# Reordering of the Vector engine's closing work in each layer: direct expert-row additions relative to the block sums taken from PSUM

A Trainium2 kernel in raw Bass, reviewed for correctness before it was run.

## The reference

~~~python
import jax
import jax.numpy as jnp
from jax import lax
import numpy as np
D_MODEL = 2048
BATCH = 1
SEQ = 256
DEPTH = 2
D_MIX = D_MODEL
ATTN_HEAD_DIM = 64
ATTN_Q_HEADS = (D_MIX // 2) // ATTN_HEAD_DIM
ATTN_KV_HEADS = ATTN_Q_HEADS // 8
ATTN_Q_WIDTH = ATTN_Q_HEADS * ATTN_HEAD_DIM
ATTN_KV_WIDTH = ATTN_KV_HEADS * ATTN_HEAD_DIM
WINDOW = 128
ATTN_BLOCK = WINDOW
ROPE_THETA = 10000.0
HGRN_HEAD_DIM = 128
HGRN_HEADS = (D_MIX // 4) // HGRN_HEAD_DIM
HGRN_WIDTH = HGRN_HEADS * HGRN_HEAD_DIM
MLSTM_HEAD_DIM = 128
MLSTM_HEADS = (D_MIX // 4) // MLSTM_HEAD_DIM
MLSTM_WIDTH = MLSTM_HEADS * MLSTM_HEAD_DIM
MLSTM_CONV = 4
CHUNK = 64
IN_SIZES = (ATTN_Q_WIDTH, ATTN_KV_WIDTH, ATTN_KV_WIDTH,
            HGRN_WIDTH, HGRN_WIDTH, HGRN_WIDTH, HGRN_WIDTH,
            2 * MLSTM_WIDTH, MLSTM_WIDTH, MLSTM_WIDTH, MLSTM_HEADS, MLSTM_HEADS)
IN_DIM = sum(IN_SIZES)
MIX_OUT = ATTN_Q_WIDTH + HGRN_WIDTH + MLSTM_WIDTH
PEER_HEADS = 8
PEER_NKEYS = 128
PEER_EXPERTS = PEER_NKEYS * PEER_NKEYS
PEER_TOPK = 16
PEER_KEY_DIM = 256
PEER_TOKEN_BLOCK = 128
NORM_EPS = 1e-6
NEG_BIG = -1e30
TINY = 1e-30
kernel_name = "hymba_hgrn2_mlstm_swa_peer_trunk"
def rms_norm(x, g):
    xf = x.astype(jnp.float32)
    y = xf * lax.rsqrt(jnp.mean(xf * xf, axis=-1, keepdims=True) + NORM_EPS)
    return (y * g.astype(jnp.float32)).astype(x.dtype)
def split_cols(t, sizes):
    return jnp.split(t, np.cumsum(sizes)[:-1].tolist(), axis=-1)
def rotary(x, pos):
    half = x.shape[-1] // 2
    inv = ROPE_THETA ** (-jnp.arange(half, dtype=jnp.float32) / half)
    ang = pos.astype(jnp.float32)[:, None] * inv[None, :]
    cos = jnp.cos(ang)[None, :, None, :]
    sin = jnp.sin(ang)[None, :, None, :]
    xf = x.astype(jnp.float32)
    x1, x2 = xf[..., :half], xf[..., half:]
    return jnp.concatenate([x1 * cos - x2 * sin, x2 * cos + x1 * sin], axis=-1).astype(x.dtype)
def causal_depthwise_conv(x, w):
    k_width, s = w.shape[0], x.shape[1]
    xp = jnp.pad(x, ((0, 0), (k_width - 1, 0), (0, 0)))
    return sum(xp[:, j:j + s] * w[j] for j in range(k_width))
def to_chunks(t, c):
    b, s, h = t.shape[:3]
    t = t.reshape((b, s // c, c, h) + t.shape[3:])
    return jnp.moveaxis(t, (1, 3), (0, 2))
def from_chunks(t):
    t = jnp.moveaxis(t, (0, 2), (1, 3))
    b, n, c, h, d = t.shape
    return t.reshape(b, n * c, h, d)
def sliding_window_attention(q, k, v, sinks):
    b, s, hq, dh = q.shape
    hkv = k.shape[2]
    g = hq // hkv
    w = ATTN_BLOCK
    n = s // w
    qb = q.reshape(b, n, w, hkv, g, dh)
    def band(t):
        tb = t.reshape(b, n, w, hkv, dh)
        prev = jnp.pad(tb, ((0, 0), (1, 0), (0, 0), (0, 0), (0, 0)))[:, :-1]
        return jnp.concatenate([prev, tb], axis=2)
    kb, vb = band(k), band(v)
    logits = jnp.einsum('bnqhgd,bnkhd->bnhgqk', qb, kb).astype(jnp.float32) * (dh ** -0.5)
    qi = jnp.arange(w)[:, None]
    kj = jnp.arange(2 * w)[None, :]
    rel = qi + w - kj
    blk = jnp.arange(n)[:, None, None]
    valid = (rel >= 0) & (rel < WINDOW) & (blk * w - w + kj >= 0)
    logits = jnp.where(valid[None, :, None, None], logits, NEG_BIG)
    sink = jnp.broadcast_to(sinks.astype(jnp.float32).reshape(1, 1, hkv, g, 1, 1),
                            logits.shape[:-1] + (1,))
    probs = jax.nn.softmax(jnp.concatenate([logits, sink], axis=-1), axis=-1)[..., :-1]
    out = jnp.einsum('bnhgqk,bnkhd->bnqhgd', probs.astype(v.dtype), vb)
    return out.reshape(b, s, hq * dh)
def hgrn2_chunkwise(q, k, v, log_f):
    b, s, h, dk = q.shape
    dv = v.shape[-1]
    qc, kc, vc, ac = (to_chunks(t.astype(jnp.float32), CHUNK) for t in (q, k, v, log_f))
    causal = jnp.tril(jnp.ones((CHUNK, CHUNK), dtype=bool))[:, :, None]
    def step(state, inp):
        qi, ki, vi, ai = inp
        cum = jnp.cumsum(ai, axis=2)
        o_inter = jnp.einsum('bhtk,bhkv->bhtv', qi * jnp.exp(cum), state)
        rel = jnp.where(causal, cum[:, :, :, None, :] - cum[:, :, None, :, :], NEG_BIG)
        scores = jnp.einsum('bhtk,bhsk,bhtsk->bhts', qi, ki, jnp.exp(rel))
        o_intra = jnp.einsum('bhts,bhsv->bhtv', scores, vi)
        last = cum[:, :, -1]
        k_dec = ki * jnp.exp(last[:, :, None, :] - cum)
        state = jnp.exp(last)[..., None] * state + jnp.einsum('bhsk,bhsv->bhkv', k_dec, vi)
        return state, o_inter + o_intra
    init = jnp.zeros((b, h, dk, dv), jnp.float32)
    _, out = lax.scan(step, init, (qc, kc, vc, ac))
    return from_chunks(out)
def mlstm_chunkwise(q, k, v, i_pre, log_f):
    b, s, h, dk = q.shape
    dv = v.shape[-1]
    qc, kc, vc, ic, fc = (to_chunks(t.astype(jnp.float32), CHUNK) for t in (q, k, v, i_pre, log_f))
    causal = jnp.tril(jnp.ones((CHUNK, CHUNK), dtype=bool))
    def step(carry, inp):
        c_st, n_st, m = carry
        qi, ki, vi, ii, fi = inp
        cum = jnp.cumsum(fi, axis=-1)
        log_d = jnp.where(causal, cum[..., :, None] - cum[..., None, :] + ii[..., None, :], NEG_BIG)
        log_inter = cum + m[..., None]
        m_t = jnp.maximum(jnp.max(log_d, axis=-1), log_inter)
        w_intra = jnp.exp(log_d - m_t[..., None])
        w_inter = jnp.exp(log_inter - m_t)
        qk = jnp.einsum('bhtd,bhsd->bhts', qi, ki) * w_intra
        num = jnp.einsum('bhts,bhsv->bhtv', qk, vi) \
            + w_inter[..., None] * jnp.einsum('bhtd,bhdv->bhtv', qi, c_st)
        den = jnp.sum(qk, axis=-1) + w_inter * jnp.einsum('bhtd,bhd->bht', qi, n_st)
        h_out = num / jnp.maximum(jnp.abs(den), jnp.exp(-m_t))[..., None]
        last = cum[..., -1]
        log_w = last[..., None] - cum + ii
        m_new = jnp.maximum(last + m, jnp.max(log_w, axis=-1))
        w_s = jnp.exp(log_w - m_new[..., None])
        decay = jnp.exp(last + m - m_new)
        c_new = decay[..., None, None] * c_st + jnp.einsum('bhs,bhsd,bhsv->bhdv', w_s, ki, vi)
        n_new = decay[..., None] * n_st + jnp.einsum('bhs,bhsd->bhd', w_s, ki)
        return (c_new, n_new, m_new), h_out
    init = (jnp.zeros((b, h, dk, dv), jnp.float32), jnp.zeros((b, h, dk), jnp.float32),
            jnp.zeros((b, h), jnp.float32))
    _, out = lax.scan(step, init, (qc, kc, vc, ic, fc))
    return from_chunks(out)
def hybrid_mixer(h, w_in, w_out, sinks, lower_bound, hgrn_gain, conv_w, i_bias, f_bias):
    b, s, _ = h.shape
    pos = jnp.arange(s)
    (qa, ka, va, qh, fh, ih, gh, qkm, vm, om, im, fm) = split_cols(h @ w_in, IN_SIZES)
    qa = rotary(qa.reshape(b, s, ATTN_Q_HEADS, ATTN_HEAD_DIM), pos)
    ka = rotary(ka.reshape(b, s, ATTN_KV_HEADS, ATTN_HEAD_DIM), pos)
    va = va.reshape(b, s, ATTN_KV_HEADS, ATTN_HEAD_DIM)
    y_attn = sliding_window_attention(qa, ka, va, sinks)
    hs = (b, s, HGRN_HEADS, HGRN_HEAD_DIM)
    fz = fh.astype(jnp.float32)
    lb = lower_bound.astype(jnp.float32)
    f_gate = lb + (1.0 - lb) * jax.nn.sigmoid(fz)
    log_f = jnp.log(jnp.maximum(f_gate, TINY))
    k_h = (1.0 - lb) * jax.nn.sigmoid(-fz)
    o_h = hgrn2_chunkwise(jax.nn.silu(qh).reshape(hs), k_h.reshape(hs), ih.reshape(hs), log_f.reshape(hs))
    y_hgrn = rms_norm(o_h.astype(h.dtype), hgrn_gain.reshape(HGRN_HEADS, HGRN_HEAD_DIM))
    y_hgrn = y_hgrn.reshape(b, s, HGRN_WIDTH) * jax.nn.silu(gh)
    qk = jax.nn.silu(causal_depthwise_conv(qkm, conv_w))
    qm, km = jnp.split(qk, 2, axis=-1)
    ms = (b, s, MLSTM_HEADS, MLSTM_HEAD_DIM)
    o_m = mlstm_chunkwise(qm.reshape(ms), (km * MLSTM_HEAD_DIM ** -0.5).reshape(ms), vm.reshape(ms),
                          im + i_bias, jax.nn.log_sigmoid((fm + f_bias).astype(jnp.float32)))
    y_mlstm = jax.nn.sigmoid(om) * o_m.reshape(b, s, MLSTM_WIDTH).astype(h.dtype)
    y = jnp.concatenate([y_attn, y_hgrn, y_mlstm], axis=-1)
    return y @ w_out
def peer_ffn(x, w_query, sub_keys, expert_u, expert_v):
    b, s, d = x.shape
    xt = x.reshape(-1, d)
    t = xt.shape[0]
    q = (xt @ w_query).reshape(t, PEER_HEADS, 2, PEER_KEY_DIM // 2)
    s1 = jnp.einsum('thd,hnd->thn', q[:, :, 0], sub_keys[0]).astype(jnp.float32)
    s2 = jnp.einsum('thd,hnd->thn', q[:, :, 1], sub_keys[1]).astype(jnp.float32)
    v1, i1 = lax.top_k(s1, PEER_TOPK)
    v2, i2 = lax.top_k(s2, PEER_TOPK)
    cand = (v1[..., :, None] + v2[..., None, :]).reshape(t, PEER_HEADS, PEER_TOPK * PEER_TOPK)
    cidx = (i1[..., :, None] * PEER_NKEYS + i2[..., None, :]).reshape(t, PEER_HEADS, PEER_TOPK * PEER_TOPK)
    top_s, sel = lax.top_k(cand, PEER_TOPK)
    idx = jnp.take_along_axis(cidx, sel, axis=-1)
    gate = jax.nn.softmax(top_s, axis=-1)
    def block(args):
        xb, ib, gb = args
        pre = jnp.einsum('td,thkd->thk', xb, expert_u[ib])
        act = jax.nn.gelu(pre.astype(jnp.float32), approximate=False) * gb
        return jnp.einsum('thk,thkd->td', act.astype(xb.dtype), expert_v[ib])
    nb = t // PEER_TOKEN_BLOCK
    out = lax.map(block, (xt.reshape(nb, PEER_TOKEN_BLOCK, d),
                          idx.reshape(nb, PEER_TOKEN_BLOCK, PEER_HEADS, PEER_TOPK),
                          gate.reshape(nb, PEER_TOKEN_BLOCK, PEER_HEADS, PEER_TOPK)))
    return out.reshape(b, s, d)
def setup_inputs(seed: int = 0) -> dict:
    key = jax.random.key(seed)
    ks = jax.random.split(key, 17)
    def nrm(k, shape, scale):
        return jax.random.normal(k, shape, jnp.float32) * scale
    return {
        'x': nrm(ks[0], (BATCH, SEQ, D_MODEL), 1.0),
        'norm_mix': 1.0 + nrm(ks[1], (DEPTH, D_MODEL), 0.02),
        'w_in': nrm(ks[2], (DEPTH, D_MODEL, IN_DIM), D_MODEL ** -0.5),
        'w_out': nrm(ks[3], (DEPTH, MIX_OUT, D_MODEL), MIX_OUT ** -0.5),
        'attn_sinks': nrm(ks[4], (DEPTH, ATTN_Q_HEADS), 0.5),
        'hgrn_lb_logits': nrm(ks[5], (DEPTH, HGRN_WIDTH), 0.5),
        'hgrn_out_norm': 1.0 + nrm(ks[6], (DEPTH, HGRN_WIDTH), 0.02),
        'mlstm_conv': nrm(ks[7], (DEPTH, MLSTM_CONV, 2 * MLSTM_WIDTH), MLSTM_CONV ** -0.5),
        'mlstm_i_bias': nrm(ks[8], (DEPTH, MLSTM_HEADS), 0.1),
        'mlstm_f_bias': jnp.linspace(3.0, 6.0, MLSTM_HEADS, dtype=jnp.float32)[None, :]
                        + nrm(ks[9], (DEPTH, MLSTM_HEADS), 0.1),
        'norm_ffn': 1.0 + nrm(ks[10], (DEPTH, D_MODEL), 0.02),
        'peer_query': nrm(ks[11], (DEPTH, D_MODEL, PEER_HEADS * PEER_KEY_DIM), D_MODEL ** -0.5),
        'peer_sub_keys': nrm(ks[12], (DEPTH, 2, PEER_HEADS, PEER_NKEYS, PEER_KEY_DIM // 2),
                             (PEER_KEY_DIM // 2) ** -0.5),
        'peer_u': nrm(ks[13], (DEPTH, PEER_EXPERTS, D_MODEL), D_MODEL ** -0.5),
        'peer_v': nrm(ks[14], (DEPTH, PEER_EXPERTS, D_MODEL), PEER_TOPK ** -0.5),
        'norm_final': 1.0 + nrm(ks[15], (D_MODEL,), 0.02),
    }
def reference(x, norm_mix, w_in, w_out, attn_sinks, hgrn_lb_logits, hgrn_out_norm, mlstm_conv,
              mlstm_i_bias, mlstm_f_bias, norm_ffn, peer_query, peer_sub_keys, peer_u, peer_v,
              norm_final):
    p = jax.nn.softmax(hgrn_lb_logits.astype(jnp.float32), axis=0)
    lower_bounds = jnp.cumsum(p, axis=0) - p[0:1]
    for l in range(DEPTH):
        h = rms_norm(x, norm_mix[l])
        x = x + hybrid_mixer(h, w_in[l], w_out[l], attn_sinks[l], lower_bounds[l], hgrn_out_norm[l],
                             mlstm_conv[l], mlstm_i_bias[l], mlstm_f_bias[l])
        h = rms_norm(x, norm_ffn[l])
        x = x + peer_ffn(h, peer_query[l], peer_sub_keys[l], peer_u[l], peer_v[l])
    return rms_norm(x, norm_final)
_drawn_inputs = setup_inputs
def setup_inputs(seed=0):
    import zlib
    import numpy as np
    out = dict(_drawn_inputs(seed))
    spreads = {}
    factors = {'attn_sinks': 4.618,
     'hgrn_out_norm': 3.004,
     'mlstm_i_bias': 22.761,
     'norm_final': 7.534,
     'norm_ffn': 2.808}
    for name, (base, spread) in spreads.items():
        noise = np.random.default_rng([zlib.crc32(name.encode()), seed]).standard_normal(out[name].shape)
        drawn = base * np.exp(spread * noise) if base else spread * noise
        out[name] = jnp.asarray(drawn.astype(out[name].dtype))
    for name, factor in factors.items():
        out[name] = (out[name] * factor).astype(out[name].dtype)
    return out
~~~

## The kernel before

This version passed the check below.

Parts that the change does not touch are left out, as marked.

~~~python
from contextlib import ExitStack
import numpy as np
import concourse.bass as bass
from concourse import mybir
ALU = mybir.AluOpType
ACT = mybir.ActivationFunctionType
F32 = mybir.dt.float32
F32R = mybir.dt.float32r
U32 = mybir.dt.uint32
I32 = mybir.dt.int32
AX_X = mybir.AxisListType.X
P = 128
SEQ, D, DEPTH = 256, 2048, 2
NB = SEQ // P
NC = D // P
EPS, NEG, TINY = 1e-6, -1e30, 1e-30
DH, NQ, NKV = 64, 16, 2
NH = 4
CONV = 4
HEADS, NKEYS, TOPK = 8, 128, 16
EXPERTS = NKEYS * NKEYS
FLOOR = 2.0 ** -60
COLS = dict(qa=0, ka=1024, va=1152, qh=1280, fh=1792, ih=2304, gh=2816, qkm=3328, vm=4352, om=4864, gates=5376)
SLABS = [("fh", COLS["fh"], 512), ("qh", COLS["qh"], 512), ("kv", COLS["ka"], 256 + 2 * NH), ("qa0", 0, 512),
         ("qa1", 512, 512), ("qkm0", COLS["qkm"], 512), ("qkm1", COLS["qkm"] + 512, 512),
         ("ih", COLS["ih"], 512), ("vm", COLS["vm"], 512), ("gh", COLS["gh"], 512), ("om", COLS["om"], 512)]
NS = len(SLABS)
KV = [name for name, _, _ in SLABS].index("kv")
NO = D // 512
QC = NC // 4
IN_PIECES, PIECES = 4 * NS, 4 * (NS + NO)
RAWS, HIS, LOS = 2, 3, 2
QP = 4
QPIECES = HEADS // 2 * QP
QTAKES = HEADS // 2
LEVELS = [64, 32, 16, 8, 4, 2, 1]
NL = len(LEVELS)
LEVEL_STEP = [9] + [10 + i for i in range(1, NL + 1)]
BATCHES = [(1, 0, 4), (1, 4, 4), (1, 8, 4), (1, 12, 4), (0, 0, 8), (0, 8, 8)]
NBATCH = len(BATCHES)
GROUPS = HEADS * NB
RING = 4
VECTOR_ROWS = TOPK // 2
U_ROWS = GROUPS * TOPK + VECTOR_ROWS
V_ROWS = GROUPS * TOPK - VECTOR_ROWS
U_TURNS, V_TURNS = U_ROWS // RING - 1, V_ROWS // RING
LAST_V = (GROUPS - 1) * TOPK
CONST = {}
# ... lines 49 to 53 left out
NCONST = _at
KEPT = P + TOPK
# ... lines 56 to 82 left out
def trunk(nc, x, norm_mix, w_in, w_out, attn_sinks, hgrn_lb_logits, hgrn_out_norm, mlstm_conv, mlstm_i_bias,
          mlstm_f_bias, norm_ffn, peer_query, peer_sub_keys, peer_u, peer_v, norm_final, consts, out):
    with ExitStack() as ctx:
        def sb(name, shape, dt=F32):
            return ctx.enter_context(nc.sbuf_tensor(name, shape, dt))
        def signal(name, per_layer, start=0):
            return Signal(ctx.enter_context(nc.semaphore(name)), per_layer, start)
# ... lines 90 to 99 left out
        PS = ctx.enter_context(nc.psum_tensor("PS", [P, 8, 512], F32))
# ... lines 101 to 390 left out
        def _(pe):
# ... lines 392 to 431 left out
            for l in range(DEPTH):
# ... lines 433 to 437 left out
                def level(i):
# ... lines 439 to 448 left out
                    else:
# ... lines 450 to 452 left out
                        L = LEVELS[i]
# ... lines 454 to 1098 left out
        def _(dve):
# ... lines 1100 to 1177 left out
            for l in range(DEPTH):
# ... lines 1179 to 1215 left out
                def difference(i):
                    w = wts[i % 2]
                    if i < NL:
                        L = LEVELS[i]
# ... lines 1220 to 1226 left out
                def weigh(i):
# ... lines 1228 to 1231 left out
                    if i < NL:
                        L = LEVELS[i]
# ... lines 1234 to 1292 left out
                R = [rows[0:NH, r, :] for r in range(6)]
# ... lines 1294 to 1501 left out
                split_to(PIECES - 1)
                take_slab(0)
                split_to(PIECES)
                take_slab(1)
                take_slab(2)
                split_first(0)
                dve.wait_ge(pieces_used.sem, pieces_used.upto(l, PIECES))
                take_last(0)
                split_first(1)
                take_block(NO - 1, 0)
                take_last(1)
                take_block(NO - 1, 1)
                def mean_square():
                    dve.wait_ge(sumsq_ready.sem, sumsq_ready.upto(l, 1))
                    dve.tensor_reduce(ss[:], ssq[:], AX_X, ALU.add)
                    dve.drain()
                    dve.tensor_scalar(ss[:], ss[:], 1.0 / D, EPS, ALU.mult, ALU.add).then_inc(var_ready.sem, 1)
                def top16(vals, idx, src, spare):
                    dve.max(vals[:, 0:8], src)
                    dve.drain()
                    dve.max_index(idx[:, 0:8], vals[:, 0:8], src)
                    dve.match_replace(spare, vals[:, 0:8], src, -3.0e38)
                    dve.drain()
                    dve.max(vals[:, 8:16], spare)
                    dve.drain()
                    dve.max_index(idx[:, 8:16], vals[:, 8:16], spare)
                k3 = [P, TOPK, TOPK]
                def top_keys(b, s):
                    top16(topv[:, s, :], topi[:, s, :], PS[:, 5, (2 * b + s) * P:(2 * b + s + 1) * P], left[:, s, :])
                def choose_first(h, b, first=False):
                    if first:
                        dve.wait_ge(first_keyed.sem, first_keyed.upto(l, b + 1))
                    elif b == 0:
                        dve.wait_ge(keyed.sem, keyed.upto(l, h))
                    top_keys(b, 0)
                def choose_second(h, b):
                    top_keys(b, 1)
                    dve.drain().then_inc(top_taken.sem, 1)
                    dve.tensor_tensor(cand.rearrange("p (i j) -> p i j", i=TOPK), bc(topv[:, 0, :].unsqueeze(2), k3),
                                      bc(topv[:, 1, :].unsqueeze(1), k3), ALU.add)
                    dve.tensor_copy(topif, topi)
                    dve.drain()
                def choose_pairs(h, b):
                    top16(tops[:], sel, cand, cand2)
                    dve.drain()
                    dve.tensor_scalar(gsum[:, 0:1], tops[:, 0:1], rstd[:, b:b + 1], -1.0, ALU.mult, ALU.mult).then_inc(tops_ready.sem, 1)
                def choose_halves(h, b):
                    dve.tensor_scalar(selhl[:, 0, :], sel, 4, None, ALU.logical_shift_right)
                    dve.tensor_scalar(selhl[:, 1, :], sel, 15, None, ALU.bitwise_and)
                    dve.drain()
                    dve.tensor_copy(selhlf, selhl)
                    dve.drain()
                    for s in range(2):
                        dve.tensor_tensor(hot[:, s], bc(selhlf[:, s, :].unsqueeze(2), k3),
                                          bc(const("iota").unsqueeze(1), k3), ALU.is_equal)
                    dve.drain()
                    for s in range(2):
                        dve.tensor_tensor(hot[:, s], hot[:, s], bc(topif[:, s, :].unsqueeze(1), k3), ALU.mult)
                    dve.drain()
                def choose_rows(h, b):
                    dve.tensor_reduce(selidx, hot, AX_X, ALU.add)
                    dve.drain()
                    dve.scalar_tensor_tensor(out=idxf, in0=selidx[:, 0, :], scalar=float(NKEYS), in1=selidx[:, 1, :],
                                             op0=ALU.mult, op1=ALU.add)
                    dve.drain()
                    dve.tensor_scalar(idx_u[b][:], idxf, layer_base[:, 0:1], None, ALU.add)
                    dve.drain().then_inc(idx_ready.sem, 1)
                    gates(h, b)
                def eight(n):
                    ks = slice(8 * n, 8 * n + 8)
                    k8 = [P, 8, TOPK]
                    dve.tensor_scalar(selhl[:, 0, ks], sel[:, ks], 4, None, ALU.logical_shift_right)
                    dve.tensor_scalar(selhl[:, 1, ks], sel[:, ks], 15, None, ALU.bitwise_and)
                    dve.drain()
                    dve.tensor_copy(selhlf[:, :, ks], selhl[:, :, ks])
                    dve.drain()
                    for s in range(2):
                        dve.tensor_tensor(hot[:, s, ks], bc(selhlf[:, s, ks].unsqueeze(2), k8),
                                          bc(const("iota").unsqueeze(1), k8), ALU.is_equal)
                    dve.drain()
                    for s in range(2):
                        dve.tensor_tensor(hot[:, s, ks], hot[:, s, ks], bc(topif[:, s, :].unsqueeze(1), k8), ALU.mult)
                    dve.drain()
                    dve.tensor_reduce(selidx[:, :, ks], hot[:, :, ks], AX_X, ALU.add)
                    dve.drain()
                    dve.scalar_tensor_tensor(out=idxf[:, ks], in0=selidx[:, 0, ks], scalar=float(NKEYS), in1=selidx[:, 1, ks],
                                             op0=ALU.mult, op1=ALU.add)
                    dve.drain()
                    dve.tensor_scalar(idx_u[0][:, ks], idxf[:, ks], layer_base[:, 0:1], None, ALU.add)
                    return dve.drain()
                def gates(h, b):
                    dve.wait_ge(gate_exped.sem, l * GROUPS + h * NB + b + 1)
                    dve.reciprocal(gsum[:, 1:2], gsum[:, 1:2])
                    dve.drain()
                    dve.tensor_scalar(gate[:, b, :], texp, gsum[:, 1:2], None, ALU.mult)
                    dve.drain()
                def choose_early():
                    choose_first(0, 0, True)
                    choose_second(0, 0)
                    dve.max(tops[:, 0:8], cand)
                    dve.drain()
                    dve.max_index(sel[:, 0:8], tops[:, 0:8], cand)
                    dve.drain()
                    dve.wait_ge(sumsq_ready.sem, sumsq_ready.upto(l, 1))
                    eight(0).then_inc(eight_ready.sem, 1)
                    dve.match_replace(cand2, tops[:, 0:8], cand, -3.0e38)
                    dve.drain()
                    dve.max(tops[:, 8:16], cand2)
                    dve.drain()
                    dve.max_index(sel[:, 8:16], tops[:, 8:16], cand2)
                    dve.drain()
                    eight(1).then_inc(idx_ready.sem, 1)
                    mean_square()
                    invert(None, std_ready.upto(l, 1))
                    dve.tensor_scalar(gsum[:, 0:1], tops[:, 0:1], rstd[:, 0:1], -1.0, ALU.mult, ALU.mult).then_inc(tops_ready.sem, 1)
                def v_indices(h, b):
                    dve.tensor_copy(idx_v[b][:], idx_u[b][:]).then_inc(vidx_ready.sem, 1)
                def dots(h, b, ks):
                    g = h * NB + b
                    for k in ks:
                        if g == 0 and RING <= k < 2 * RING:
                            dve.wait_ge(second_u_loaded[k % RING].sem, second_u_loaded[k % RING].upto(l, 16))
                            r = vrow[k % RING]
                        else:
                            dve.wait_ge(u_loaded[k % RING].sem, u_turn(l, g, k))
                            r = urow[k % RING]
                        dve.tensor_tensor_reduce(r, r, hn[:, b, :], 1.0, 0.0, ALU.mult, ALU.add, pre[:, b, k:k + 1]
                                                 ).then_inc(u_free.sem, 1)
                def dots_between(h, b, k, hc, bc_, *first):
                    dots(h, b, [k])
                    choose_first(hc, bc_, *first)
                    dots(h, b, [k + 1])
                    choose_second(hc, bc_)
                    dots(h, b, [k + 2])
                    choose_pairs(hc, bc_)
                    dots(h, b, [k + 3])
                    choose_halves(hc, bc_)
                    dots(h, b, [k + 4])
                    choose_rows(hc, bc_)
                def activate(h, b):
                    dve.drain().then_inc(dotted.sem, 1)
                    dve.wait_ge(gelued.sem, l * GROUPS + h * NB + b + 1)
                    dve.tensor_tensor(act_k[:, b, :], act_k[:, b, :], gate[:, b, :], ALU.mult).then_inc(act_ready.sem, 1)
                def take_sum(h, b):
                    dve.wait_ge(v_free.sem, v_free.upto(l, (h * NB + b + 1) * TOPK))
                    dve.tensor_tensor(xs[:, b, :], xs[:, b, :], bank(0, 4), ALU.add)
                    return dve.drain().then_inc(sum_taken.sem, 1)
                def take_last_sum():
                    dve.wait_ge(v_free.sem, v_free.upto(l, V_ROWS))
                    for o in range(NO):
                        r = xs[:, NB - 1, o * 512:(o + 1) * 512]
                        dve.tensor_tensor(r, r, bank(o), ALU.add).then_inc(x1_final.sem, 1)
                    dve.drain().then_inc(sum_taken.sem, 1)
                def add_row(n):
                    dve.wait_ge(u_loaded[n % RING].sem, u_turn(l, GROUPS, n))
                    r = xs[:, NB - 1, :]
                    dve.scalar_tensor_tensor(out=r, in0=urow[n % RING], scalar=act_k[:, NB - 1, 2 * n + 1:2 * n + 2], in1=r,
                                             op0=ALU.mult, op1=ALU.add)
                    dve.drain().then_inc(u_free.sem, 1)
                def dve_head(h, r, i=None):
                    dots(h, 1, range(0, 2))
                    if i is not None:
                        split_query(i, 3 * r)
                    dots(h, 1, range(2, 7))
                    dots_between(h, 1, 7, h + 1, 0)
                    v_indices(h, 1)
                    dots(h, 1, range(12, TOPK))
                    activate(h, 1)
                    take_sum(h, 0)
                    dots(h + 1, 0, range(0, 2))
                    if i is not None and r == 0:
                        split_query(i, 1)
                    dots(h + 1, 0, range(2, 5))
                    dots_between(h + 1, 0, 5, h + 1, 1)
                    v_indices(h + 1, 0)
                    dots(h + 1, 0, range(10, 13))
                    if i is not None and r == 0:
                        split_query(i, 2)
                    dots(h + 1, 0, range(13, TOPK))
                    activate(h + 1, 0)
                    take_sum(h, 1)
                choose_early()
                v_indices(0, 0)
                split_first(2)
                gates(0, 0)
                dots(0, 0, range(2))
                split_first(3)
                dots_between(0, 0, 2, 0, 1, True)
                dots(0, 0, range(7, TOPK))
                activate(0, 0)
                for i in range(HEADS // 2 - 1):
                    for r in range(2):
                        dve_head(2 * i + r, r, i)
                dve_head(HEADS - 2, 0)
                v_indices(HEADS - 1, 1)
                dots(HEADS - 1, 1, range(8))
                if l + 1 < DEPTH:
                    split_piece(l + 1, 0)
                dots(HEADS - 1, 1, range(8, TOPK))
                activate(HEADS - 1, 1)
                take_sum(HEADS - 1, 0)
                dve.drain().then_inc(x0_final.sem, 1)
                dve.tensor_scalar(layer_base[:], layer_base[:], float(EXPERTS), None, ALU.add)
                add_row(0)
                add_row(1)
                variance(0, sumsq_ready.upto(l, 2))
                add_row(2)
                invert(0, std_ready.upto(l, 2))
                normalise(l + 1, 0)
                add_row(3)
                add_row(4)
                if l + 1 < DEPTH:
                    take_mix(l + 1, range(0, 1))
                add_row(5)
                if l + 1 < DEPTH:
                    take_mix(l + 1, range(1, 2))
                add_row(6)
                add_row(7)
                take_last_sum()
                if l + 1 < DEPTH:
                    take_mix(l + 1, range(2, 4))
                variance(1, sumsq_ready.upto(l, 3))
                invert(1, std_ready.upto(l, 3))
                normalise(l + 1, 1)
                if l + 1 < DEPTH:
                    take_mix(l + 1, range(4, 8))
                    split_piece(l + 1, 1)
_INS = ["x", "norm_mix", "w_in", "w_out", "attn_sinks", "hgrn_lb_logits", "hgrn_out_norm", "mlstm_conv", "mlstm_i_bias",
        "mlstm_f_bias", "norm_ffn", "peer_query", "peer_sub_keys", "peer_u", "peer_v", "norm_final"]
def kernel(**inputs):
    import numpy as _np
    import concourse.bacc as _bacc
    from concourse import mybir as _mybir
    from concourse.bass_utils import run_bass_kernel_spmd as _run
    nc = _bacc.Bacc("TRN2", target_bir_lowering=False, num_devices=1)
    arrays, args = {}, []
    for name in _INS:
        arrays[f"in_{name}_dram"] = _np.ascontiguousarray(inputs[name])
    arrays["consts_dram"] = constants()
    for name, a in arrays.items():
        args.append(nc.dram_tensor(name, a.shape, _mybir.dt.from_np(a.dtype), kind="ExternalInput").ap())
    out = nc.dram_tensor("out_dram", (1, SEQ, D), F32, kind="ExternalOutput").ap()
    trunk(nc, *args, out)
    r = _run(nc, [arrays], core_ids=[0])
    return r.results[0]["out_dram"]
~~~

## The change

At the end of each layer the Vector engine adds eight expert rows of the last group straight into the residual of block 1, while TensorE accumulates the other rows in PSUM. The change issues the first of these additions right after the last group's activations, ahead of the block 0 sum. The engine then does useful work while TensorE finishes the previous group, instead of idling on `v_free`. The two steps touch different halves of `xs`, so the arithmetic is unchanged.

~~~diff
--- before.py
+++ after.py
@@ -1698,12 +1698,12 @@
                 if l + 1 < DEPTH:
                     split_piece(l + 1, 0)
                 dots(HEADS - 1, 1, range(8, TOPK))
                 activate(HEADS - 1, 1)
+                add_row(0)
                 take_sum(HEADS - 1, 0)
                 dve.drain().then_inc(x0_final.sem, 1)
                 dve.tensor_scalar(layer_base[:], layer_base[:], float(EXPERTS), None, ALU.add)
-                add_row(0)
                 add_row(1)
                 variance(0, sumsq_ready.upto(l, 2))
                 add_row(2)
                 invert(0, std_ready.upto(l, 2))
~~~

## The check

The check is the build for the chip, then a run in the instruction-level simulator with its race detector on. The run must end, and the outputs must be finite and agree with the reference within bounds. The ways it can end:

A. it passes
B. a data race: two accesses to the same memory (SBUF, PSUM or DRAM) that nothing orders, a PSUM bank conflict among them
C. a semaphore race: a wait that different increments can meet, or an increment or clear that is not ordered with a wait and can change what the wait sees
D. deadlock or hang: instructions wait on each other for ever, whether the build finds the cycle, the simulator stops, or the run times out
E. NaN or inf turns up in an output or on the way
F. wrong values: finite, but they differ from the reference by more than the check allows
G. a read of memory that was never written or still holds another tile's data, or an access out of bounds
H. the build refuses the kernel: no space, an operand or instruction that the hardware rules do not allow, or a check of the builder such as low-precision accumulation
I. the chip stops the program with an error

## The review, before the run

**What moves.** The order was `activate(7,1)`, `take_sum(7,0)`, `x0_final`, `layer_base`, `add_row(0)`. It is now `activate(7,1)`, `add_row(0)`, `take_sum(7,0)`, and so on. Each layer still makes the same number of increments on `u_free`, `sum_taken` and `x0_final`.

**`act_k`, written by `activate`, read by `add_row(0)` (highest risk).**
- `activate` ends with `dve.tensor_tensor(act_k[:, b, :], act_k[:, b, :], gate[:, b, :], ALU.mult).then_inc(act_ready.sem, 1)`. With b = 1 it writes `act_k[:, 1, 0:16]`, and no drain follows.
- `add_row(0)` issues one wait, `dve.wait_ge(u_loaded[0].sem, u_turn(l, GROUPS, 0))`. It then runs `scalar_tensor_tensor` with `scalar=act_k[:, NB - 1, 2 * n + 1:2 * n + 2]`, which is `act_k[:, 1, 1:2]`. That column lies inside the range just written.
- Before the change, `take_sum(7,0)` stood between them and ends in `return dve.drain().then_inc(sum_taken.sem, 1)`; another drain carried `x0_final`. Those drains ordered the read, and both now come after it.
- The drain inside `add_row` also follows the read. The drain at the head of `activate` precedes the write.
- Program order on the Vector engine does not cover this. The Trainium skill's VectorE page reports that a per-partition scalar operand produced by the preceding Vector op is read stale without a semaphore or an intervening op. The file drains between dependent Vector ops throughout, for example between the two ops on `ss` in `mean_square`.

**Could the `u_loaded` wait order it indirectly?**
- Row 256 goes into `urow[0]`. That slot is free once the dot product of row 252 (k = 12 of group 15) has incremented `u_free`, which is before `activate(7,1)`. Its index comes from `v_indices(HEADS - 1, 1)`, earlier still. Neither gives an edge from the `act_k` multiply.
- An indirect edge would need the load queue to wait on something downstream of `act_ready` for group 15. The plausible path is V row 244 waiting for row 240 to be consumed by TensorE.
- The queue code is not shown. The matching interleave is U rows 256–259 beside V rows 240–243, whose slots are freed by rows 236–239 of group 14. No edge arises there.

**Deadlock.** `add_row(0)` now precedes `sum_taken` for group 14. Group 15 uses the same banks 0–3 (`bank(0, 4)`, then `bank(o)`), so its matmuls must wait for that sum. If row 256 were queued behind V row 244, this would close a cycle. With four slots per ring, row 256 should be issued well before then. `take_sum(7,0)` itself waits for 240 V rows, all from groups 0–14, whose earlier sums are already taken.

**`xs`.** `add_row(0)` updates `xs[:, 1, :]` and `take_sum(7,0)` updates `xs[:, 0, :]`. The last earlier write to block 1 is `take_sum(6,1)`, which drained. `add_row(1)` follows the drain of `add_row(0)`. Safe.

**`urow` and `u_free`.** The `u_loaded` wait precedes the read and the drain carries the increment. The order of `u_free` increments stays dots of rows 252–255, then rows 256 onwards. Safe.

**PSUM.** The move adds no PSUM access; `take_sum` keeps its `v_free` wait. Safe.

**`layer_base` and `x0_final`.** Both only come later; the x0 path still has `take_sum` and its drains before `x0_final`. Safe.

**Shapes and numerics.** All operands are unchanged, and the two sums fall in different blocks. If the simulator executes Vector ops in order, the values would look right, so the race detector is what would object.

**Least trusted place:** the boundary between the last line of `activate` and the `scalar=` operand of `add_row(0)`. A `dve.drain()` between them would restore the order.

Chances: A 7%, B 82%, C 1%, D 6%, E 1%, F 2%, G 1%, H 0%, I 0%.

Forecast: B.

## The result

The version failed with a data race.

~~~text
RaceCondition: Single-core race (core 0)
READ(act_k) without proper synchronization with prior op WRITE(act_k) which is DVE instruction #1404, but this READ is only synchronized with DVE instructions through #1403.
Prior Instruction I-14019 : DVE TensorTensor wait:S[gelued]>=16 out=[dt.float32@act_k_set+16:[[32, 128], [1, 16]]] in=[dt.float32@act_k_set+16:[[32, 128], [1, 16]], dt.float32@gate_set+16:[[32, 128], [1, 16]]] op=AluOpType.mult  update:S[act_ready]++1
Current Instruction I-14021 : DVE TensorScalarPtr wait:S[u_loaded0]>=1024 out=[dt.float32@xs_set+2048:[[4096, 128], [1, 2048]]] in=[dt.float32@work_set:[[16384, 128], [1, 2048]], dt.float32@act_k_set+17:[[32, 128], [1, 1]], dt.float32@xs_set+2048:[[4096, 128], [1, 2048]]] op0=AluOpType.mult reverse0=False op1=AluOpType.add reverse1=False apply_transpose=False is_tensor_scalar_addr=False is_scalar_tensor_tensor=True is_tensor_tensor_scan=False negate_second_output=False 
~~~

## The repair

A later version passed the same check. Against the failing version:

~~~diff
--- before.py
+++ after.py
@@ -1693,18 +1693,19 @@
                     for r in range(2):
                         dve_head(2 * i + r, r, i)
                 dve_head(HEADS - 2, 0)
                 v_indices(HEADS - 1, 1)
                 dots(HEADS - 1, 1, range(8))
                 if l + 1 < DEPTH:
                     split_piece(l + 1, 0)
                 dots(HEADS - 1, 1, range(8, TOPK))
                 activate(HEADS - 1, 1)
+                dve.drain()
                 add_row(0)
                 take_sum(HEADS - 1, 0)
                 dve.drain().then_inc(x0_final.sem, 1)
                 dve.tensor_scalar(layer_base[:], layer_base[:], float(EXPERTS), None, ALU.add)
                 add_row(1)
                 variance(0, sumsq_ready.upto(l, 2))
                 add_row(2)
                 invert(0, std_ready.upto(l, 2))
                 normalise(l + 1, 0)
~~~

## Why

**The fault.** The change placed `add_row(0)` directly after `activate(HEADS - 1, 1)`. The last instruction of `activate` is `dve.tensor_tensor(act_k[:, b, :], act_k[:, b, :], gate[:, b, :], ALU.mult).then_inc(act_ready.sem, 1)`, and no drain follows it. The first computing instruction of `add_row(0)` reads `scalar=act_k[:, NB - 1, 2 * n + 1:2 * n + 2]`. With n = 0 that is column 1 of block 1, which the multiply has just written.

**The message, read against the code.**
- The write I-14019 waits for `S[gelued]>=16`. The code waits for `l * GROUPS + h * NB + b + 1`, and l = 0, h = 7, b = 1 give 0 + 14 + 1 + 1 = 16. This is the last group of the first layer.
- Its output starts at `act_k_set+16` and runs for 16 elements, so it covers columns 16 to 31 of each partition.
- The read I-14021 takes `act_k_set+17`, one element per partition, which lies inside that range. Its output `xs_set+2048` is block 1 of `xs`.
- The read waits for `S[u_loaded0]>=1024`, which is 64 loads at 16 each. Rows 0, 4, ..., 256 are 65 rows in slot 0. Row 4 of group 0 is counted on `second_u_loaded` instead, so row 256 is the 64th.

The read's only wait therefore concerns the arrival of the expert row. It says nothing about the multiply. The detector finds the read ordered after Vector instructions through #1403, while the write is #1404. The drain at the head of `activate`, `dve.drain().then_inc(dotted.sem, 1)`, comes before the write and cannot order it. The drain inside `add_row` comes after the read.

**Why the earlier order passed.** `take_sum(HEADS - 1, 0)` stood between the two and ends in `return dve.drain().then_inc(sum_taken.sem, 1)`. The `x0_final` drain followed it. These drains had the job of publishing `act_k`, though they were written to signal other things. The move put `add_row(0)` ahead of both.

**The repair.** Its single added line, `dve.drain()` between `activate(HEADS - 1, 1)` and `add_row(0)`, removes the fault. The Vector engine finishes the multiply before the next instruction reads the column. This is a cure rather than a way to quiet the detector, because it supplies the missing ordering. Every other line of that diff is context. The new position of `add_row(0)` is kept, and that version passed. So the early row addition closes no cycle with `sum_taken` in the checked run, and the move passes the check once the drain is there.

A Vector wait on `act_ready` at the count of this increment should order the pair too (not run).

**Not settled.** The run stopped at this report in the first layer. The code is the same in the second layer, so the same pair should be unordered there (not run). The report does not name instruction #1403. Nothing shown says whether the values would have been right in the simulator, or whether the reordering with its extra drain saves time.

## On a chip

Harm is possible on a chip. The Trainium skill's VectorE page reports a per-partition scalar operand read stale when the Vector instruction just before produced it with no semaphore between; its measured producer was a `tensor_reduce`, not this `tensor_tensor`. A stale read here would weight the row by the value before the gate multiply, since the multiply is in place, though a long stall on `u_loaded` could hide it; no chip run of this kernel is shown.

## The review in hindsight

The review was right in letter and cause. The deciding step was to ask which drains had stood between the write and the read before the move: "Those drains ordered the read, and both now come after it." It also computed the operand as `act_k[:, 1, 1:2]`, which the report shows as `act_k_set+17`.

It then asked whether the `u_loaded` wait could order the multiply indirectly through slot reuse and index production, and found no edge. The report agrees, stopping at #1403.

There are two small weaknesses. It applied the stale-scalar measurement to any preceding Vector op, while the page measured particular producers. Its dismissal of a deadlock rested on "should be issued well before then", an argument about queue order rather than a closed count, since the queue code is not shown. The passing repair, which keeps the early `add_row(0)`, later settled that question for the checked run.

## What to carry to other kernels

When an instruction is moved earlier on one engine, list the drains and waits it has jumped over, and check which of its operands they were ordering, even if they were written to signal something else. On the Vector engine, a helper that ends in a write with only a `then_inc` leaves its result unordered for the next instruction on the same engine, unless a drain comes between or that instruction waits for the increment or for something downstream of it. Program order on VectorE is not enough for a read after a write: for a scalar operand, look for a drain or a wait on the write's own increment between the two; a wait on some other operand's load does not by itself order them.
